# A change to a kernel

A Trainium2 kernel in Tile. Each change is traced through the code before it is run; then its result is given, and at the end why.

## The inputs

From the reference program:

~~~python
D_MODEL = 1024
BATCH = 1
SEQ = 1024
DEPTH = 2
N_MIXERS = 2
GRID_W = 64
Q_BLOCK = 128
EPS = 1e-6
A_HEAD_DIM = 64
A_N_HEADS = D_MODEL // (2 * A_HEAD_DIM)
A_ROT = A_HEAD_DIM // 4
ROPE_THETA_1D = 500000.0
B_HEAD_DIM = 128
B_N_HEADS = D_MODEL // B_HEAD_DIM
B_N_KV = max(1, B_N_HEADS // 4)
B_GROUP = B_N_HEADS // B_N_KV
ROPE_THETA_AXIAL = 10000.0
D_FF = -(-8 * D_MODEL // (3 * 256)) * 256
N_A_LAYERS = (DEPTH + 1) // 2
N_B_LAYERS = DEPTH // 2
kernel_name = "hybrid_diffattn_axialgqa_adaln_encoder"
_drawn_inputs = setup_inputs
def setup_inputs(seed: int = 0) -> dict:
    key = jax.random.key(seed)
    ks = jax.random.split(key, 24)
    f32 = jnp.float32
    D = D_MODEL
    nrm = lambda k, shape, s: jax.random.normal(k, shape, f32) * s
    b_qkv_out = B_N_HEADS * B_HEAD_DIM + 2 * B_N_KV * B_HEAD_DIM
    return {
        "x": nrm(ks[0], (BATCH, SEQ, D), 1.0),
        "c": nrm(ks[1], (BATCH, D), 1.0),
        "ada_w": nrm(ks[2], (DEPTH, D, 6 * D), 0.5 * D ** -0.5),
        "ada_b": nrm(ks[3], (DEPTH, 6 * D), 0.01),
        "norm1_g": 1.0 + nrm(ks[4], (DEPTH, D), 0.02),
        "norm2_g": 1.0 + nrm(ks[5], (DEPTH, D), 0.02),
        "a_w_qkv": nrm(ks[6], (N_A_LAYERS, D, 3 * D), D ** -0.5),
        "a_w_o": nrm(ks[7], (N_A_LAYERS, D, D), D ** -0.5),
        "a_lam_q1": nrm(ks[8], (N_A_LAYERS, A_HEAD_DIM), 0.1),
        "a_lam_k1": nrm(ks[9], (N_A_LAYERS, A_HEAD_DIM), 0.1),
        "a_lam_q2": nrm(ks[10], (N_A_LAYERS, A_HEAD_DIM), 0.1),
        "a_lam_k2": nrm(ks[11], (N_A_LAYERS, A_HEAD_DIM), 0.1),
        "a_subln_g": 1.0 + nrm(ks[12], (N_A_LAYERS, 2 * A_HEAD_DIM), 0.02),
        "b_w_qkv": nrm(ks[13], (N_B_LAYERS, D, b_qkv_out), D ** -0.5),
        "b_w_o": nrm(ks[14], (N_B_LAYERS, B_N_HEADS * B_HEAD_DIM, D), (B_N_HEADS * B_HEAD_DIM) ** -0.5),
        "b_qnorm_g": 1.0 + nrm(ks[15], (N_B_LAYERS, B_HEAD_DIM), 0.02),
        "b_knorm_g": 1.0 + nrm(ks[16], (N_B_LAYERS, B_HEAD_DIM), 0.02),
        "f_w_in": nrm(ks[17], (DEPTH, D, 2 * D_FF), D ** -0.5),
        "f_w_out": nrm(ks[18], (DEPTH, D_FF, D), D_FF ** -0.5),
        "final_g": 1.0 + nrm(ks[19], (D,), 0.02),
    }
def setup_inputs(seed=0):
    import zlib
    import numpy as np
    out = dict(_drawn_inputs(seed))
    spreads = {}
    factors = {'ada_b': 3.309,
     'norm1_g': 8.0,
     'norm2_g': 6.912,
     'a_lam_q1': 6.535,
     'a_lam_k1': 8.0,
     'a_lam_q2': 64.0,
     'a_subln_g': 8.0,
     'b_qnorm_g': 8.0,
     'b_knorm_g': 8.0,
     'final_g': 8.307,
     'a_lam_k2': 8.0}
    for name, (base, spread) in spreads.items():
        noise = np.random.default_rng([zlib.crc32(name.encode()), seed]).standard_normal(out[name].shape)
        drawn = base * np.exp(spread * noise) if base else spread * noise
        out[name] = __import__('jax').numpy.asarray(drawn.astype(out[name].dtype))
    for name, factor in factors.items():
        out[name] = (out[name] * factor).astype(out[name].dtype)
    return out
~~~

## The kernel

This version passes the check below. Parts that the changes do not touch are left out, as marked.

~~~python
import numpy as np
import concourse.bass as bass
import concourse.tile as tile
from concourse import mybir
from concourse.masks import make_identity
F32 = mybir.dt.float32
F32R = mybir.dt.float32r
AF = mybir.ActivationFunctionType
ALU = mybir.AluOpType
AX = mybir.AxisListType
P = 128
S = 1024
D = 1024
KT = 8
NF = 22
CH = 512
EPS = 1e-6
WAHEAD = 150
SAHEAD = 60
L1_STEP = 2.6
FMAX = 3.40281e38
PSUM = bass.MemoryType.PSUM
C_ADAB = 0
C_N1 = 96
C_N2 = 112
C_FG = 128
C_C = 136
C_SUB = 144
C_QG = 145
C_KG = 146
C_LAM = 148
C_END = C_LAM
SH_A = [i ^ 8 if i < 16 else i for i in range(32)]
SH_B = [i ^ 16 for i in range(32)]
class Trunk:
    def __init__(self, tc, a, out):
        self.tc, self.nc, self.a, self.out = tc, tc.nc, a, out
        self.cnt = 0
        self.wlo = None
    def nm(self, s):
        self.cnt += 1
        return f"{s}_{self.cnt}"
    def t(self, pool, tag, shape=None, dt=F32):
        return pool.tile(list(shape or [P, S]), dt, tag=tag, name=self.nm(tag))
    def hslot(self, dt=F32R):
        return self.t(self.hp, "h", [P, CH], dt)
    def hpair(self):
        return (self.hslot(), self.hslot())
    def bank(self, tag):
        return self.t(self.banks[tag], tag, [P, CH])
    def weights(self, src, n=S, dst=None, raw=None):
        nc = self.nc
        if raw is None:
            raw = self.t(self.wp, "wraw")
        nc.sync.dma_start(out=raw[:, :n], in_=src)
        if dst is None:
            dst = self.t(self.wp, "whi", dt=F32R), self.t(self.wp, "wlo", dt=F32R)
        hi, lo = dst
        with self.tc.high_priority(offset=WAHEAD):
            self.split(hi[:, :n], lo[:, :n], raw[:, :n], self.wlo)
        return hi, lo
    def split(self, hi, lo, src, eng=None):
        self.nc.scalar.copy(out=hi, in_=src)
        (eng or self.nc.vector).tensor_tensor(out=lo, in0=src, in1=hi.bitcast(F32), op=ALU.subtract)
    def mm3(self, ps, w, xs, n, w0=0, first=True, last=True):
        whi, wlo = w
        mm = self.nc.tensor.matmul
        for k in range(n):
            ws = slice((w0 + k) * P, (w0 + k + 1) * P)
            xh, xl = xs[k]
            mm(ps, lhsT=whi[:, ws], rhs=xh, start=first and k == 0, stop=False)
            mm(ps, lhsT=whi[:, ws], rhs=xl, start=False, stop=False)
            mm(ps, lhsT=wlo[:, ws], rhs=xh, start=False, stop=last and k == n - 1)
    def ada_steps(self, layer, j, dst, pool, tag, apool):
        nc = self.nc
        box = {}
        def step(kt):
            w = self.t(pool, tag)
            nc.sync.dma_start(out=w, in_=self.a["ada_w"][layer, kt * P:(kt + 1) * P, j * D:(j + 1) * D])
            if kt == 0:
                box["acc"] = self.t(apool, "acc")
            if pool is self.wp:
                dst = box["acc"] if kt == 0 else w
                nc.scalar.activation(out=dst, in_=w, func=AF.Copy, scale=self.cond[:, kt:kt + 1])
                if kt:
                    nc.gpsimd.tensor_tensor(out=box["acc"], in0=box["acc"], in1=w, op=ALU.add)
            else:
                self.ada_acc(box["acc"], w, kt)
        def fin():
            ps = self.bank("M")
            self.rowsum(ps, box["acc"], 8)
            self.ada_out(ps, dst, layer, j, 0, 8)
        return [lambda kt=kt: step(kt) for kt in range(8)] + [fin]
    def ada_acc(self, acc, w, kt):
        sc = self.cond[:, kt:kt + 1]
        if kt == 0:
            self.nc.vector.tensor_scalar(out=acc, in0=w, scalar1=sc, scalar2=None, op0=ALU.mult)
        else:
            self.nc.vector.scalar_tensor_tensor(out=acc, in0=w, scalar=sc, in1=acc, op0=ALU.mult, op1=ALU.add)
    def ada_out(self, ps, dst, layer, j, d0, n):
        b = C_ADAB + layer * 48 + j * 8 + d0
        self.nc.vector.tensor_tensor(out=dst[:, d0:d0 + n], in0=ps[:, :n], in1=self.sm[:, b:b + n], op=ALU.add)
    def make_a(self, dst, g_col, scale):
        self.nc.vector.scalar_tensor_tensor(out=dst, in0=scale, scalar=1.0, in1=g_col, op0=ALU.add, op1=ALU.mult)
    def norm_acc(self, pool, x, d, box, eng=None, n=CH):
        nc = self.nc
        sq = self.t(pool, "sq" if d else "sqa", [P, CH])
        nc.scalar.activation(out=sq[:, :n], in_=x, func=AF.Square)
        if d == 0:
            box["sq"] = sq
        else:
            (eng or nc.gpsimd).tensor_tensor(out=box["sq"][:, :n], in0=box["sq"][:, :n], in1=sq[:, :n], op=ALU.add)
    def rowsum(self, ps, sq, n=4):
        for i in range(n):
            self.nc.tensor.matmul(ps[:, i:i + 1], lhsT=sq[:, i * P:(i + 1) * P], rhs=self.ones[:, 0:1], start=True, stop=True)
    def bcast(self, ps, r, n=4):
        nc = self.nc
        hi = self.t(self.sp, "rhi", [P, 4], F32R)
        lo = self.t(self.sp, "rlo", [P, 4], F32R)
        nc.vector.tensor_copy(out=hi[:, :n], in_=r)
        nc.vector.tensor_tensor(out=lo[:, :n], in0=r, in1=hi[:, :n].bitcast(F32), op=ALU.subtract)
        for i in range(n):
            o = ps[:, i * P:(i + 1) * P]
            nc.tensor.matmul(o, lhsT=hi[:, i:i + 1].to_broadcast([P, P]), rhs=self.identr, start=True, stop=False)
            nc.tensor.matmul(o, lhsT=lo[:, i:i + 1].to_broadcast([P, P]), rhs=self.identr, start=False, stop=True)
    def norm_rb(self, sq, n=4):
        nc = self.nc
        ps = self.bank("A")
        self.rowsum(ps, sq, n)
        v = self.t(self.sp, "v8", [P, 4])
        nc.vector.tensor_scalar(out=v[:, :n], in0=ps[:, :n], scalar1=1.0 / D, scalar2=EPS, op0=ALU.mult, op1=ALU.add)
        r = self.t(self.sp, "r8", [P, 4])
        nc.gpsimd.tensor_tensor(out=r[:, :n], in0=v[:, :n], in1=self.nhalf[:, :n], op=ALU.pow)
        self.bcast(ps, r[:, :n], n)
        return ps
    def norm_apply(self, pool, xs, rb, av, bv, hs):
        nc = self.nc
        def step(d):
            u = self.t(pool, "nt", [P, CH])
            b = bv[:, d:d + 1]
            nc.vector.scalar_tensor_tensor(out=u, in0=xs[d], scalar=av[:, d:d + 1], in1=rb, op0=ALU.mult, op1=ALU.mult)
            hi, lo = hs[d] = self.hpair()
            nc.scalar.activation(out=hi, in_=u, func=AF.Identity, bias=b, scale=1.0)
            nc.vector.scalar_tensor_tensor(out=lo, in0=u, scalar=b, in1=hi.bitcast(F32), op0=ALU.add, op1=ALU.subtract)
        return [lambda d=d: step(d) for d in range(KT)]
    def rope(self, pool, tag, z, cos, sin, mask, out, eng=None):
        nc = self.nc
        sh = self.t(pool, tag)
        nc.vector.stream_shuffle(sh, z, mask)
        eng = eng or nc.vector
        nc.gpsimd.tensor_tensor(out=z, in0=z, in1=cos, op=ALU.mult)
        eng.tensor_tensor(out=sh, in0=sh, in1=sin, op=ALU.mult)
        eng.tensor_tensor(out=out, in0=z, in1=sh, op=ALU.add)
    def split_halves(self, q):
        r = []
        for c in range(2):
            hl = self.hpair()
            self.split(hl[0], hl[1], q[:, c * CH:(c + 1) * CH])
            r.append(hl)
        return r
# ... lines 161 to 186 left out
    def v_natural(self, vp, vt):
        nc = self.nc
        hi = self.t(vp, "v", dt=F32R)
        lo = self.t(vp, "v", dt=F32R)
        for half in range(2):
            ps = self.bank("T")
            for i in range(4):
                k = half * 4 + i
                nc.tensor.transpose(ps[:, i * P:(i + 1) * P], vt[:, k * P:(k + 1) * P], self.ident)
            cs = slice(half * CH, half * CH + CH)
            self.split(hi[:, cs], lo[:, cs], ps)
        return hi, lo
    def p_tiles(self, pp):
        return [(self.t(pp, "pt", [P, 4, 256], F32R), self.t(pp, "pt", [P, 4, 256], F32R)) for _ in range(2)]
    def p_transpose(self, w, pt, qb):
        nc = self.nc
        for half in range(2):
# ... lines 204 to 209 left out
            self.split(hi[:, :, qb * P:(qb + 1) * P], lo[:, :, qb * P:(qb + 1) * P], src)
    def av(self, v, pt, ps):
        mm = self.nc.tensor.matmul
        vh, vl = v
        for k in range(KT):
            ks = slice(k * P, (k + 1) * P)
            hi, lo = pt[k // 4][0][:, k % 4, :], pt[k // 4][1][:, k % 4, :]
            mm(ps, lhsT=vh[:, ks], rhs=hi, start=(k == 0), stop=False)
            mm(ps, lhsT=vl[:, ks], rhs=hi, start=False, stop=False)
            mm(ps, lhsT=vh[:, ks], rhs=lo, start=False, stop=(k == KT - 1))
    def attention(self, units, fills, part1, part2, after, depth=2):
        st = [part1(*un) for un in units[:depth]]
        late = None
# ... lines 223 to 236 left out
    def run(self):
        tc, nc, a = self.tc, self.nc, self.a
        with tc.tile_pool(name="cp", bufs=1) as cp, tc.tile_pool(name="sp", bufs=2) as sp, \
                tc.tile_pool(name="wp", bufs=2) as wp, \
                tc.tile_pool(name="hp", bufs=50) as hp, \
                tc.tile_pool(name="pss", bufs=2, space=PSUM) as pss, \
                tc.tile_pool(name="pst", bufs=2, space=PSUM) as pst, \
                tc.tile_pool(name="psa", bufs=1, space=PSUM) as psa, \
                tc.tile_pool(name="psm", bufs=1, space=PSUM) as psm:
            self.cp, self.sp, self.wp, self.hp, self.pss = cp, sp, wp, hp, pss
            self.banks = {"T": pst, "A": psa, "M": psm}
            sm = self.sm = cp.tile([P, C_END], F32, name="sm")
            nc.sync.dma_start(out=sm, in_=a["small"])
            self.ident = cp.tile([P, P], F32, name="ident")
            make_identity(nc, self.ident)
            self.identr = cp.tile([P, P], F32R, name="identr")
            nc.vector.tensor_copy(out=self.identr, in_=self.ident)
            self.ones = cp.tile([P, 1], F32, name="ones")
            nc.vector.memset(self.ones, 1.0)
            self.nhalf = cp.tile([P, 8], F32, name="nhalf")
            nc.vector.memset(self.nhalf, -0.5)
            self.cond = cp.tile([P, 8], F32, name="cond")
            nc.scalar.activation(out=self.cond, in_=sm[:, C_C:C_C + 8], func=AF.Silu)
            self.mods = [[cp.tile([P, 8], F32, name=f"mod{i}_{j}") for j in range(6)] for i in range(2)]
            self.avec = [[cp.tile([P, 8], F32, name=f"a{i}_{j}") for j in range(2)] for i in range(2)]
            o_dram = [self.dram(f"o{i}") for i in range(2)]
            x_dram = self.dram("xs")
            hs, proj0 = self.start()
            ow = self.layer0_attn(hs, proj0, o_dram[0])
            hs = self.ffn(0, ow, x_dram)
            ow = self.layer1_attn(hs, o_dram[1], x_dram)
            self.ffn(1, ow, None)
    def dram(self, name):
        return self.tc.dram_tile([KT, P, S], F32, name=name)
    def start(self):
        nc, a = self.nc, self.a
        m, av = self.mods[0], self.avec[0][0]
        hs = [[None] * KT, [None] * KT]
        S0, S1 = self.t(self.pss, "S"), self.t(self.pss, "S")
        accs = [[S0[:, :CH], S0[:, CH:]], [S1[:, :CH], S1[:, CH:]], [self.bank("T"), None]]
        with self.tc.tile_pool(name="st", bufs=2) as st, self.tc.tile_pool(name="stx", bufs=4) as stx, \
                self.tc.tile_pool(name="stw", bufs=1) as stw, \
                self.tc.tile_pool(name="sta", bufs=4) as sta:
# ... lines 280 to 295 left out
            def norm(c, rows):
                for d in range(KT):
                    ps = self.bank("AT"[d % 2])
                    for i in range(4):
                        nc.tensor.transpose(ps[:, i * P:(i + 1) * P], rows[i][:, d * P:(d + 1) * P], self.ident)
                    xs[c][d] = self.hslot(F32)
                    nc.scalar.copy(out=xs[c][d], in_=ps)
            def load_ada(q):
                for j in (1, 0):
                    aq[q, j] = w = self.t(sta, "aq", [P, 8, 256])
                    c0 = j * D + q * 256
                    nc.sync.dma_start(out=w, in_=a["ada_w"][0, :, c0:c0 + 256].rearrange("(k p) n -> p k n", p=P))
# ... lines 308 to 351 left out
        self.w0 = ws[2]
        return hs, accs
    def lam(self, tp):
        nc, cp, sm = self.nc, self.cp, self.sm
        raw = self.t(tp, "tmp")
# ... lines 357 to 360 left out
        s = cp.tile([P, 2], F32, name="lams")
        nc.vector.tensor_reduce(out=s, in_=pr, op=ALU.add, axis=AX.X)
        e = cp.tile([P, 2], F32, name="lame")
        nc.scalar.activation(out=e, in_=s, func=AF.Exp)
        lam = cp.tile([P, 4], F32, name="lam")
# ... lines 366 to 375 left out
        self.subg = cp.tile([P, 1], F32, name="subg")
        nc.vector.tensor_scalar(out=self.subg, in0=sm[:, C_SUB:C_SUB + 1], scalar1=0.8, scalar2=None, op0=ALU.mult)
    def layer0_attn(self, hs, tiles, od):
        nc, tc, a = self.nc, self.tc, self.a
        m = self.mods[0]
        self.wlo = nc.gpsimd
        with tc.tile_pool(name="a_tab", bufs=1, reuse_waits="tile") as tab, \
                tc.tile_pool(name="a_v", bufs=2, reuse_waits="tile") as vp, \
                tc.tile_pool(name="a_tmp", bufs=3, reuse_waits="tile") as tp, \
                tc.tile_pool(name="a_e", bufs=5, reuse_waits="tile") as ep, \
                tc.tile_pool(name="a_p", bufs=6, reuse_waits="tile") as pp:
# ... lines 387 to 392 left out
            def rope_fin(h, i, z):
                self.rope(tp, "tmp", z, cos, sin, SH_A, z, nc.gpsimd if h else None)
                ready[h, i] = self.pack_k(z) if i else self.pack_q(z)
            def evac(i, z, c, ps):
                nc.scalar.activation(out=z[:, c * CH:(c + 1) * CH], in_=ps, func=AF.Copy, scale=0.125 if i == 0 else 1.0)
            def qkv_steps(h):
                box = {}
                def mm(i, c):
                    if c == 0:
                        box["w"] = self.weights(a["wqkvA"][h * 3 + i])
                        box["z"] = self.t(tab, "vz") if i == 2 else self.t(tp, "tmp")
                    ps = self.bank("M")
                    self.mm3(ps, box["w"], hs[c], KT)
                    evac(i, box["z"], c, ps)
                    if c == 1:
                        if i < 2:
                            rope_fin(h, i, box["z"])
                        else:
                            vt[h] = box["z"]
                return [lambda i=i, c=c: mm(i, c) for i in range(3) for c in range(2)]
# ... lines 413 to 416 left out
                        tiles[i][c] = self.bank("M")
# ... lines 418 to 423 left out
            vs = {0: self.v_natural(vp, vt[0])}
            ada = []
            for j in (2, 4, 3):
                ada += self.ada_steps(0, j, m[j], self.wp, "wraw", tab)
            fills = []
            wo = self.wo = OutProj(self, a["woA"], od, a["xT"], m[2])
            for h in range(8):
                f = qkv_steps(h + 1) if h < 7 else wo.part_a()
                e = ada[h * 4:(h + 1) * 4]
                for u in range(8):
# ... lines 434 to 437 left out
            def part1(h, u):
                if u % 4 == 0:
                    s4[h, u // 4] = self.t(self.sp, "s4", [P, 4])
                return self.diff_scores(ready[h, 0], ready[h, 1], u, ep, s4[h, u // 4])
            def part2(h, u, w):
                if u % 2 == 0:
                    pts[0] = self.p_tiles(pp)
                self.p_transpose(w, pts[0], u % 2)
# ... lines 446 to 482 left out
        with self.tc.high_priority(offset=SAHEAD):
# ... lines 484 to 488 left out
        nc, sp = self.nc, self.sp
        o = self.t(tp, "tmp")
        nc.scalar.copy(out=o[:, :CH], in_=ps)
# ... lines 492 to 509 left out
    def layer1_attn(self, hs, od, xsrc):
        nc, tc, a = self.nc, self.tc, self.a
        m = self.mods[1]
        with tc.tile_pool(name="b_tab", bufs=1, reuse_waits="tile") as tab, \
                tc.tile_pool(name="b_v", bufs=2, reuse_waits="tile") as vp, \
                tc.tile_pool(name="b_tmp", bufs=4, reuse_waits="tile") as tp, \
                tc.tile_pool(name="b_e", bufs=3, reuse_waits="tile") as ep, \
                tc.tile_pool(name="b_p", bufs=6, reuse_waits="tile") as pp:
# ... lines 518 to 520 left out
            ks, vs, qs, vt = {}, {}, {}, {}
            def steps(idx, kind, n, reload=False, bank=None):
                box = {}
                def mm(c):
# ... lines 525 to 541 left out
                    if c == 1:
                        fin()
                def fin():
                    if kind == "v":
                        vt[n] = box["z"]
                        return
                    ps = self.bank("M")
                    self.rowsum(ps, box["sq"], 8)
                    ss = self.t(self.sp, "qss", [P, 8])
                    nc.vector.tensor_scalar(out=ss, in0=ps[:, :8], scalar1=1.0 / 128, scalar2=EPS, op0=ALU.mult, op1=ALU.add)
                    r = self.t(self.sp, "qr", [P, 8])
                    nc.gpsimd.tensor_tensor(out=r, in0=ss, in1=self.nhalf, op=ALU.pow)
                    q = box["sq"]
                    self.rope(ep, "e", box["z"], cos, sin, SH_B, q)
                    if kind == "k":
                        for c in range(2):
                            rb = self.bank("M")
                            self.bcast(rb, r[:, c * 4:c * 4 + 4])
                            cs = slice(c * CH, c * CH + CH)
                            nc.vector.tensor_tensor(out=q[:, cs], in0=q[:, cs], in1=rb, op=ALU.mult)
                        ks[n] = self.split_halves(q)
                    else:
                        nc.vector.tensor_scalar(out=r, in0=r, scalar1=128.0 ** -0.5, scalar2=None, op0=ALU.mult)
                        qs[n] = (self.split_halves(q), r)
# ... lines 566 to 580 left out
            for i, f in enumerate(proj):
                fills[int(i * L1_STEP)].append(f)
            p0 = int(17 * L1_STEP) + 1
            for i, f in enumerate(wo.part_a()):
                fills[p0 + i * (64 - p0) // 16].append(f)
            units = [(h, u) for h in range(8) for u in range(8)]
            pts = {}
            def part1(h, u):
                return self.gqa_scores(qs[h], ks[h // 4], u, ep)
            def part2(h, u, w):
                if u % 2 == 0:
                    pts[0] = self.p_tiles(pp)
                self.p_transpose(w, pts[0], u % 2)
# ... lines 594 to 613 left out
        ps = self.t(self.pss, "S")
# ... lines 615 to 622 left out
        sm = self.t(self.sp, "sum1", [P, 1])
        with self.tc.high_priority(offset=SAHEAD):
# ... lines 625 to 630 left out
    def ffn(self, layer, wo, xdst):
        nc, tc, a = self.nc, self.tc, self.a
        m = self.mods[layer]
        gate2 = m[5]
        groups = [range(0, 6), range(6, 12), range(12, 17), range(17, 22)]
        with tc.tile_pool(name="n1", bufs=2, reuse_waits="tile") as npool, \
                tc.tile_pool(name="gp", bufs=24, reuse_waits="tile") as gp, \
                tc.tile_pool(name="gf", bufs=2, reuse_waits="tile") as gfp, \
                tc.tile_pool(name="gfa", bufs=1, reuse_waits="tile") as gfa, \
                tc.tile_pool(name="aw", bufs=2, reuse_waits="tile") as awp:
            self.make_a(self.avec[layer][1], self.sm[:, C_N2 + layer * 8:C_N2 + layer * 8 + 8], m[4])
            hs = [None, None]
            xs = wo.xs
            hs = [[None] * KT, [None] * KT]
            todo = []
            for c in range(2):
                sq = wo.part_b(npool, gp, c, todo)
                todo = self.norm_apply(npool, xs[c], self.norm_rb(sq), self.avec[layer][1], m[3], hs[c])
            for s in todo:
                s()
            ada = []
            if layer == 0:
                for i, j in ((0, 5), (1, 1), (1, 0), (1, 2), (1, 4), (1, 3), (1, 5)):
                    ada += self.ada_steps(i, j, self.mods[i][j], awp, "aw", gfa)
            na = 0
            for gi, fs in enumerate(groups):
                gs = [[], []]
                lead = 2 if gi == 0 else 0
                for c in range(2 if lead else 0):
                    for f in fs[:lead]:
                        self.ffn_in(layer, f, c, self.w_in(layer, f), hs, gs, gp, gfp)
                for f in fs[lead:]:
                    w = self.w_in(layer, f)
                    for c in range(2):
                        self.ffn_in(layer, f, c, w, hs, gs, gp, gfp)
                    want = min((f + 1) * len(ada) // 20, len(ada))
                    while na < want:
                        ada[na]()
                        na += 1
                last = gi == len(groups) - 1
                src = lambda d: self.weights(a["w_out"][layer, d, :, fs[0] * P:(fs[-1] + 1) * P], len(fs) * P)
                if not last:
                    for d in range(KT):
                        w = src(d)
                        for c in range(2):
                            self.ffn_out(w, gs[c], d, gate2, xs[c][d])
                    continue
                if layer == 0:
                    self.make_a(self.avec[1][0], self.sm[:, C_N1 + 8:C_N1 + 16], self.mods[1][1])
                hn = [[None] * KT, [None] * KT]
                todo = [lambda: None] * KT
                parts = [(0, 0, CH), (1, 0, CH)] if layer == 0 else [(0, 0, CH), (1, 0, CH // 2), (1, CH // 2, CH)]
                for c, n0, n1 in parts:
                    box = {}
                    n = n1 - n0
                    xc = [x[:, n0:n1] for x in xs[c]]
                    gc = [(hi[:, n0:n1], lo[:, n0:n1]) for hi, lo in gs[c]]
                    cs = slice(c * CH + n0, c * CH + n1)
                    for d in range(KT):
                        self.ffn_out(src(d), gc, d, gate2, xc[d], n)
                        if layer == 0:
                            nc.sync.dma_start(out=xdst[d, :, cs], in_=xc[d])
                        self.norm_acc(npool, xc[d], d, box, nc.vector if layer and d == KT - 1 else None, n)
                        if todo:
                            todo.pop(0)()
                    rb = self.norm_rb(box["sq"], n // P)
                    if layer == 0:
                        todo = self.norm_apply(npool, xs[c], rb, self.avec[1][0], self.mods[1][0], hn[c])
                    else:
                        todo = [lambda d=d, n=n, cs=cs, rb=rb, x=xc[d]: self.final(npool, x, rb, d, n, cs) for d in range(KT)]
                for s in todo:
                    s()
        return hn
    def final(self, pool, x, rb, d, n, cs):
        t = self.t(pool, "nt", [P, CH])
        self.nc.vector.scalar_tensor_tensor(out=t[:, :n], in0=x, scalar=self.sm[:, C_FG + d:C_FG + d + 1], in1=rb[:, :n], op0=ALU.mult, op1=ALU.mult)
        self.nc.sync.dma_start(out=self.out[d, :, cs], in_=t[:, :n])
    def w_in(self, layer, f):
        return [self.weights(self.a["w_in"][layer, 2 * f + i]) for i in range(2)]
    def ffn_in(self, layer, f, c, w, hs, gs, gp, gfp):
        nc = self.nc
        ps = self.t(self.pss, "S")
        for i in range(2):
            self.mm3(ps[:, i * CH:(i + 1) * CH], w[i], hs[c], KT)
        g = self.t(gfp, "gf", [P, CH])
        hi, lo = self.t(gp, "g", [P, CH], F32R), self.t(gp, "g", [P, CH], F32R)
        nc.scalar.activation(out=g, in_=ps[:, :CH], func=AF.Silu)
        nc.vector.tensor_tensor(out=g, in0=g, in1=ps[:, CH:], op=ALU.mult)
        self.split(hi, lo, g)
        gs[c].append((hi, lo))
    def ffn_out(self, w, gs, d, gate2, x, n=CH):
        ps = self.bank(("T", "T", "M")[d % 3])[:, :n]
        self.mm3(ps, w, gs, len(gs))
        self.nc.vector.scalar_tensor_tensor(out=x, in0=ps, scalar=gate2[:, d:d + 1], in1=x, op0=ALU.mult, op1=ALU.add)
class OutProj:
    def __init__(self, tr, w, od, xsrc, gate):
        self.tr, self.w, self.od, self.xsrc, self.gate = tr, w, od, xsrc, gate
        self.xs = [[None] * KT, [None] * KT]
        self.os = [[None] * 8, [None] * 8]
    def store(self, h, c, o):
        tr = self.tr
        if h < 7:
            tr.nc.sync.dma_start(out=self.od[h, :, c * CH:(c + 1) * CH], in_=o)
        else:
            self.os[c][h] = tr.hpair()
            tr.split(*self.os[c][h], o)
    def load(self, h):
        tr = self.tr
        f = tr.t(tr.wp, "wraw")
        tr.nc.sync.dma_start(out=f, in_=self.od[h])
        for c in range(2):
            self.os[c][h] = tr.hpair()
            tr.split(*self.os[c][h], f[:, c * CH:(c + 1) * CH])
    def acc(self, w, c, d, h0, n):
        tr = self.tr
        ps = tr.bank("M" if h0 == 0 else ("T", "T", "M")[d % 3])
        tr.mm3(ps, w, self.os[c][h0:h0 + n], n)
        x = self.xs[c][d]
        tr.nc.vector.scalar_tensor_tensor(out=x, in0=ps, scalar=self.gate[:, d:d + 1], in1=x, op0=ALU.mult, op1=ALU.add)
    def part_a(self):
        tr = self.tr
        def step(d, c):
            if c == 0:
                if d == 0:
                    for h in range(4):
                        self.load(h)
                if d in (2, 3):
                    self.load(d + 2)
                self.wa = tr.weights(self.w[d, :, :CH], CH)
            self.xs[c][d] = tr.hslot(F32)
            tr.nc.sync.dma_start(out=self.xs[c][d], in_=self.xsrc[d, :, c * CH:(c + 1) * CH])
            self.acc(self.wa, c, d, 0, 4)
        return [lambda d=d, c=c: step(d, c) for d in range(KT) for c in range(2)]
    def part_b(self, npool, gp, c, todo):
        tr = self.tr
        if c == 0:
            self.ws = []
            for d in range(KT):
                dst = tr.t(gp, "g", [P, CH], F32R), tr.t(gp, "g", [P, CH], F32R)
                self.ws.append(tr.weights(self.w[d, :, CH:], CH, dst))
        box = {}
        for d in range(KT):
            self.acc(self.ws[d], c, d, 4, 4)
            tr.norm_acc(npool, self.xs[c][d], d, box)
            if todo:
                todo.pop(0)()
        return box["sq"]
def _tiles(w):
    k, n = w.shape
    return w.reshape(k // P, P, n // P, P).transpose(2, 1, 0, 3).reshape(n // P, P, k)
def _rope_tables():
    f32 = np.float32
    def angles(pos, half, theta):
        freqs = (f32(theta) ** (-np.arange(half, dtype=f32) / f32(half))).astype(f32)
        ang = pos.astype(f32)[:, None] * freqs[None, :]
        return np.cos(ang).astype(f32).T, np.sin(ang).astype(f32).T
    t = np.arange(S)
    ta = np.zeros((2, P, S), f32)
    ta[0] = 1.0
    c, s = angles(t, 8, 500000.0)
    for b in (0, 64):
        ta[0, b:b + 8] = c
        ta[0, b + 8:b + 16] = c
        ta[1, b:b + 8] = -s
        ta[1, b + 8:b + 16] = s
    tb = np.zeros((2, P, S), f32)
    for half, pos in ((0, t // 64), (1, t % 64)):
        c, s = angles(pos, 32, 10000.0)
        for q in range(2):
            b = half * 64 + q * 32
            tb[0, b:b + 16] = c[q * 16:q * 16 + 16]
            tb[0, b + 16:b + 32] = c[q * 16:q * 16 + 16]
            tb[1, b:b + 16] = -s[q * 16:q * 16 + 16]
            tb[1, b + 16:b + 32] = s[q * 16:q * 16 + 16]
    return ta, tb
def _perm_b():
    p = []
    for half in range(2):
        for q in range(2):
            b = half * 64 + q * 16
            p += list(range(b, b + 16)) + list(range(b + 32, b + 48))
    return np.array(p)
def _pack(inputs):
    g = {k: np.asarray(v) for k, v in inputs.items()}
    f32 = np.float32
    arr = {}
# ... lines 817 to 829 left out
    arr["w_out"] = np.stack([_tiles(g["f_w_out"][i]) for i in range(2)])
    ta, tb = _rope_tables()
    arr["ropeA"], arr["ropeB"] = ta, tb
    sm = np.zeros((P, C_END), f32)
# ... lines 834 to 846 left out
def kernel(**inputs):
# ... lines 848 to 851 left out
    aps = {k: nc.dram_tensor(f"in_{k}", v.shape, mybir.dt.from_np(v.dtype), kind="ExternalInput").ap() for k, v in arrays.items()}
    out = nc.dram_tensor("out_t", (KT, P, S), F32, kind="ExternalOutput").ap()
# ... lines 854 to 859 left out
~~~

## The check

Each version is built for the chip and then run in the instruction-level simulator with its race detector on. The run must end, and the outputs must be finite and agree with the reference within bounds. A version can fail by a data race, a semaphore race, a deadlock, NaN or inf, wrong values, a read of memory that it has not written, or a refusal by the build. The simulator fills memory that was never written with NaN and refuses most reads of bytes that still belong to an earlier tile. Tile gives a tile its slot at its first write; tiles of one tag take their slots in the order in which the code first writes them, while other ready work may be reordered; a deadlock over slots is found when the kernel is built.

## Change 1, to the kernel above

~~~diff
--- before.py
+++ after.py
@@ -15,7 +15,11 @@
 NF = 22
 CH = 512
 EPS = 1e-6
-WAHEAD = 150
+WAHEAD = 60
+FT = 8
+LEAD = 2
+RP = 4
+RAW = 5
 SAHEAD = 60
 L1_STEP = 2.6
 FMAX = 3.40281e38
@@ -91,6 +95,23 @@
             self.rowsum(ps, box["acc"], 8)
             self.ada_out(ps, dst, layer, j, 0, 8)
         return [lambda kt=kt: step(kt) for kt in range(8)] + [fin]
+    def ada_half(self, layer, j, dst, pool, half):
+        nc = self.nc
+        box = {}
+        c0 = j * D + half * CH
+        def step(kt):
+            w = self.w_tile(self.a["ada_w"][layer, kt * P:(kt + 1) * P, c0:c0 + CH])
+            if kt == 0:
+                box["acc"] = self.t(pool, "acc", [P, CH])
+            acc = box["acc"]
+            nc.scalar.activation(out=w if kt else acc, in_=w, func=AF.Copy, scale=self.cond[:, kt:kt + 1])
+            if kt:
+                nc.gpsimd.tensor_tensor(out=acc, in0=acc, in1=w, op=ALU.add)
+        def fin():
+            ps = self.bank("M")
+            self.rowsum(ps, box["acc"], 4)
+            self.ada_out(ps, dst, layer, j, 4 * half, 4)
+        return [lambda kt=kt: step(kt) for kt in range(8)] + [fin]
     def ada_acc(self, acc, w, kt):
         sc = self.cond[:, kt:kt + 1]
         if kt == 0:
@@ -104,7 +125,7 @@
         self.nc.vector.scalar_tensor_tensor(out=dst, in0=scale, scalar=1.0, in1=g_col, op0=ALU.add, op1=ALU.mult)
     def norm_acc(self, pool, x, d, box, eng=None, n=CH):
         nc = self.nc
-        sq = self.t(pool, "sq" if d else "sqa", [P, CH])
+        sq = self.t(pool, "ft", [P, CH])
         nc.scalar.activation(out=sq[:, :n], in_=x, func=AF.Square)
         if d == 0:
             box["sq"] = sq
@@ -136,7 +157,7 @@
     def norm_apply(self, pool, xs, rb, av, bv, hs):
         nc = self.nc
         def step(d):
-            u = self.t(pool, "nt", [P, CH])
+            u = self.t(pool, "ft", [P, CH])
             b = bv[:, d:d + 1]
             nc.vector.scalar_tensor_tensor(out=u, in0=xs[d], scalar=av[:, d:d + 1], in1=rb, op0=ALU.mult, op1=ALU.mult)
             hi, lo = hs[d] = self.hpair()
@@ -237,13 +258,12 @@
     def run(self):
         tc, nc, a = self.tc, self.nc, self.a
         with tc.tile_pool(name="cp", bufs=1) as cp, tc.tile_pool(name="sp", bufs=2) as sp, \
-                tc.tile_pool(name="wp", bufs=2) as wp, \
                 tc.tile_pool(name="hp", bufs=50) as hp, \
                 tc.tile_pool(name="pss", bufs=2, space=PSUM) as pss, \
                 tc.tile_pool(name="pst", bufs=2, space=PSUM) as pst, \
                 tc.tile_pool(name="psa", bufs=1, space=PSUM) as psa, \
                 tc.tile_pool(name="psm", bufs=1, space=PSUM) as psm:
-            self.cp, self.sp, self.wp, self.hp, self.pss = cp, sp, wp, hp, pss
+            self.cp, self.sp, self.hp, self.pss = cp, sp, hp, pss
             self.banks = {"T": pst, "A": psa, "M": psm}
             sm = self.sm = cp.tile([P, C_END], F32, name="sm")
             nc.sync.dma_start(out=sm, in_=a["small"])
@@ -261,10 +281,12 @@
             self.avec = [[cp.tile([P, 8], F32, name=f"a{i}_{j}") for j in range(2)] for i in range(2)]
             o_dram = [self.dram(f"o{i}") for i in range(2)]
             x_dram = self.dram("xs")
-            hs, proj0 = self.start()
-            ow = self.layer0_attn(hs, proj0, o_dram[0])
+            with tc.tile_pool(name="wp0", bufs=2) as self.wp:
+                hs, proj0 = self.start()
+                ow = self.layer0_attn(hs, proj0, o_dram[0])
             hs = self.ffn(0, ow, x_dram)
-            ow = self.layer1_attn(hs, o_dram[1], x_dram)
+            with tc.tile_pool(name="wp1", bufs=2, reuse_waits="tile") as self.wp:
+                ow = self.layer1_attn(hs, o_dram[1], x_dram)
             self.ffn(1, ow, None)
     def dram(self, name):
         return self.tc.dram_tile([KT, P, S], F32, name=name)
@@ -423,13 +445,13 @@
                     vt[0] = z
             vs = {0: self.v_natural(vp, vt[0])}
             ada = []
-            for j in (2, 4, 3):
+            for j in (2, 4, 3, 5):
                 ada += self.ada_steps(0, j, m[j], self.wp, "wraw", tab)
             fills = []
             wo = self.wo = OutProj(self, a["woA"], od, a["xT"], m[2])
             for h in range(8):
                 f = qkv_steps(h + 1) if h < 7 else wo.part_a()
-                e = ada[h * 4:(h + 1) * 4]
+                e = ada[h * 36 // 7:(h + 1) * 36 // 7]
                 for u in range(8):
                     n, k = len(f), len(e)
                     fills.append(f[-(-u * n // 8):-(-(u + 1) * n // 8)] + e[u * k // 8:(u + 1) * k // 8])
@@ -580,6 +602,11 @@
             fills = [[] for _ in range(64)]
             for i, f in enumerate(proj):
                 fills[int(i * L1_STEP)].append(f)
+            ada = []
+            for j in (2, 4, 3, 5):
+                ada += self.ada_steps(1, j, m[j], self.wp, "wraw", tab)
+            for i, f in enumerate(ada):
+                fills[4 + i * 44 // 36].append(f)
             p0 = int(17 * L1_STEP) + 1
             for i, f in enumerate(wo.part_a()):
                 fills[p0 + i * (64 - p0) // 16].append(f)
@@ -628,99 +655,231 @@
             nc.vector.reciprocal(out=sm, in_=sm)
         nc.gpsimd.tensor_scalar(out=e, in0=e, scalar1=sm, scalar2=0.0, op0=ALU.mult, op1=ALU.add)
         return e
+    def norm_parts(self, ft, bslot, tmp, xs, rb, av, bv, c, h0, ops):
+        nc = self.nc
+        h1 = {}
+        def h_of(d, h):
+            u = self.t(ft, "ft", [P, CH])
+            nc.vector.scalar_tensor_tensor(out=u, in0=xs[d], scalar=av[:, d:d + 1], in1=rb, op0=ALU.mult, op1=ALU.mult)
+            nc.scalar.activation(out=h, in_=u, func=AF.Identity, bias=bv[:, d:d + 1], scale=1.0)
+            return h
+        def put(i, f, eng=None):
+            hi, lo = bslot(), bslot()
+            self.split(hi, lo, f, eng)
+            ops[i].append((hi, lo))
+        def comb(i, a, b, op, eng=None, eng2=None):
+            t = self.t(ft, "ft", [P, CH])
+            (eng or nc.vector).tensor_tensor(out=t, in0=a, in1=b, op=op)
+            return lambda: put(i, t, eng2)
+        def step0(d):
+            h0[d] = h_of(d, bslot(F32))
+            if d < 4:
+                put(2, h0[d])
+            else:
+                comb(4, h0[d], h0[d - 4], ALU.subtract)()
+        def step1(d):
+            e, f = h_of(d, self.t(ft, "ft", [P, CH])), h_of(d + 4, tmp())
+            comb(3, e, f, ALU.subtract)()
+            put(5, f)
+            comb(6, h0[d], e, ALU.add, nc.gpsimd, nc.gpsimd)()
+            h1[d] = f
+        def step2(d):
+            f = h1[d]
+            p1 = comb(1, h0[d], f, ALU.add, nc.gpsimd)
+            p7 = comb(7, h0[d + 4], f, ALU.add)
+            p1()
+            p7()
+        if c == 0:
+            return [lambda d=d: step0(d) for d in (0, 4, 1, 5, 2, 6, 3, 7)]
+        return [lambda d=d: step1(d) for d in range(4)] + [lambda d=d: step2(d) for d in range(4)]
+    def w_tile(self, src):
+        raw = self.t(self.rw, "raw", [P, CH])
+        self.nc.sync.dma_start(out=raw, in_=src)
+        return raw
+    def w_pair(self):
+        return self.t(self.rp, "whi", [P, CH], F32R), self.t(self.rp, "wlo", [P, CH], F32R)
+    def w_split(self, src):
+        hi, lo = self.w_pair()
+        raw = self.w_tile(src)
+        with self.tc.high_priority(offset=WAHEAD):
+            self.split(hi, lo, raw)
+        return hi, lo
+    def w_operands(self, layer, f):
+        raw = {}
+        def blk(i, j):
+            if (i, j) not in raw:
+                raw[i, j] = self.w_tile(self.a["w_in"][layer, 2 * f + i - 1, :, (j - 1) * CH:j * CH])
+            return raw[i, j]
+        comb = {1: (1, 1, 2, 2, ALU.add, False), 2: (2, 1, 2, 2, ALU.add, True), 5: (1, 1, 1, 2, ALU.add, False),
+                6: (2, 1, 1, 1, ALU.subtract, False), 7: (1, 2, 2, 2, ALU.subtract, True)}
+        def get(i):
+            hi, lo = self.w_pair()
+            if i in comb:
+                a, b, c, d, op, last = comb[i]
+                x, y = blk(a, b), blk(c, d)
+                t = x if last else y if i == 6 else self.t(self.rw, "raw", [P, CH])
+                with self.tc.high_priority(offset=WAHEAD):
+                    self.nc.gpsimd.tensor_tensor(out=t, in0=x, in1=y, op=op)
+                    self.split(hi, lo, t)
+            else:
+                x = blk(*{3: (1, 1), 4: (2, 2), 8: (1, 2), 9: (2, 1)}[i])
+                with self.tc.high_priority(offset=WAHEAD):
+                    self.split(hi, lo, x)
+            return hi, lo
+        return get
     def ffn(self, layer, wo, xdst):
         nc, tc, a = self.nc, self.tc, self.a
         m = self.mods[layer]
         gate2 = m[5]
-        groups = [range(0, 6), range(6, 12), range(12, 17), range(17, 22)]
-        with tc.tile_pool(name="n1", bufs=2, reuse_waits="tile") as npool, \
-                tc.tile_pool(name="gp", bufs=24, reuse_waits="tile") as gp, \
-                tc.tile_pool(name="gf", bufs=2, reuse_waits="tile") as gfp, \
-                tc.tile_pool(name="gfa", bufs=1, reuse_waits="tile") as gfa, \
-                tc.tile_pool(name="aw", bufs=2, reuse_waits="tile") as awp:
+        with tc.tile_pool(name="hb", bufs=22, reuse_waits="tile") as hb, \
+                tc.tile_pool(name="gp", bufs=8, reuse_waits="tile") as gp, \
+                tc.tile_pool(name="aa", bufs=1, reuse_waits="tile") as aa, \
+                tc.tile_pool(name="rw", bufs=RAW, reuse_waits="tile") as rw, \
+                tc.tile_pool(name="rp", bufs=RP, reuse_waits="tile") as rp, \
+                tc.tile_pool(name="ft", bufs=FT, reuse_waits="tile") as ft:
+            self.rp, self.rw = rp, rw
             self.make_a(self.avec[layer][1], self.sm[:, C_N2 + layer * 8:C_N2 + layer * 8 + 8], m[4])
-            hs = [None, None]
             xs = wo.xs
-            hs = [[None] * KT, [None] * KT]
+            cnt = [0, 0]
+            def wslot():
+                cnt[0] += 1
+                return self.t(gp, "g", [P, CH], F32R) if cnt[0] <= 8 else self.t(hb, "hb", [P, CH], F32R)
+            def bslot(dt=F32R):
+                cnt[1] += 1
+                n = cnt[1]
+                return self.hslot(dt) if n <= 18 or 24 < n <= 40 or 56 < n <= 62 else self.t(hb, "hb", [P, CH], dt)
+            ops = {i: [] for i in range(1, 8)}
+            h0 = {}
             todo = []
             for c in range(2):
-                sq = wo.part_b(npool, gp, c, todo)
-                todo = self.norm_apply(npool, xs[c], self.norm_rb(sq), self.avec[layer][1], m[3], hs[c])
+                sq = wo.part_b(ft, wslot, c, todo)
+                todo = self.norm_parts(ft, bslot, lambda: self.t(gp, "g", [P, CH]), xs[c], self.norm_rb(sq), self.avec[layer][1], m[3], c, h0, ops)
+            for s in todo[:4]:
+                s()
+            late = todo[4:]
+            ada = []
+            if layer == 0:
+                for i, j in ((1, 1), (1, 0)):
+                    for half in range(2):
+                        ada += self.ada_half(i, j, self.mods[i][j], aa, half)
+            gs = [[], []]
+            unit = {}
+            tt = nc.vector.tensor_tensor
+            f_tile = lambda: self.t(ft, "ft", [P, CH])
+            flip = [0]
+            def prod(i, get):
+                n = flip[0] % 7
+                flip[0] += 1
+                if n < 4:
+                    if n % 2 == 0:
+                        unit["S"] = self.t(self.pss, "S")
+                    ps = unit["S"][:, n % 2 * CH:(n % 2 + 1) * CH]
+                else:
+                    ps = self.bank("TTA"[n - 4])
+                self.mm3(ps, get(i), ops[i], 4)
+                return ps
+            def add(t, ps):
+                tt(out=t, in0=t, in1=ps, op=ALU.add)
+            def plain(f, c):
+                get = self.w_operands(layer, f)
+                ps = self.t(self.pss, "S")
+                for h, (i, j) in enumerate((((5, 2), (8, 4)), ((2, 2), (4, 4))) if c == 0 else (((5, 5), (3, 3)), ((9, 3), (2, 5)))):
+                    o = ps[:, h * CH:(h + 1) * CH]
+                    self.mm3(o, get(i[0]), ops[i[1]], 4, last=False)
+                    self.mm3(o, get(j[0]), ops[j[1]], 4, first=False)
+                g = f_tile()
+                nc.scalar.activation(out=g, in_=ps[:, :CH], func=AF.Silu)
+                glu(c, g, ps[:, CH:])
+            def glu(c, x, y):
+                hi, lo = self.t(gp, "g", [P, CH], F32R), self.t(gp, "g", [P, CH], F32R)
+                tt(out=x, in0=x, in1=y, op=ALU.mult)
+                self.split(hi, lo, x)
+                gs[c].append((hi, lo))
+            def fast(f, mid):
+                get = self.w_operands(layer, f)
+                gate1, up1, gate0, up0 = (f_tile() for _ in range(4))
+                nc.scalar.copy(out=gate1, in_=prod(3, get))
+                p = prod(1, get)
+                nc.scalar.copy(out=gate0, in_=p)
+                tt(out=up1, in0=gate1, in1=p, op=ALU.add)
+                mid()
+                p = prod(5, get)
+                tt(out=gate0, in0=gate0, in1=p, op=ALU.subtract)
+                add(gate1, p)
+                nc.scalar.activation(out=gate1, in_=gate1, func=AF.Silu)
+                add(up1, prod(6, get))
+                if ada:
+                    ada.pop(0)()
+                add(gate0, prod(7, get))
+                p = prod(2, get)
+                tt(out=up1, in0=up1, in1=p, op=ALU.subtract)
+                nc.scalar.copy(out=up0, in_=p)
+                p = prod(4, get)
+                add(gate0, p)
+                add(up0, p)
+                if ada:
+                    ada.pop(0)()
+                nc.scalar.activation(out=gate0, in_=gate0, func=AF.Silu)
+                glu(1, gate1, up1)
+                glu(0, gate0, up0)
+            def w_out(p, h):
+                return self.w_split(a["w_out"][layer, p, h])
+            def out(p):
+                cur = [gs[0][:], gs[1][:]]
+                gs[0].clear(), gs[1].clear()
+                def go():
+                    for h in range(4):
+                        w = w_out(p, h)
+                        for d in (2 * h, 2 * h + 1):
+                            for c in range(2):
+                                self.ffn_out(w, cur[c], d, gate2, xs[c][d])
+                return go
+            for c in range(2):
+                for f in range(LEAD):
+                    plain(f, c)
+                if c == 0:
+                    for s in late:
+                        s()
+            pend = out(0)
+            for f in range(LEAD, NF - 1):
+                fast(f, pend or (lambda: None))
+                pend = out(f // 2) if f % 2 else None
+            for c in range(2):
+                plain(NF - 1, c)
+            if layer == 0:
+                self.make_a(self.avec[1][0], self.sm[:, C_N1 + 8:C_N1 + 16], self.mods[1][1])
+            hn = [[None] * KT, [None] * KT]
+            todo = [lambda: None] * KT
+            ws = [w_out(NF // 2 - 1, h) for h in range(4)]
+            parts = [(0, 0, CH), (1, 0, CH)] if layer == 0 else [(0, 0, CH), (1, 0, CH // 2), (1, CH // 2, CH)]
+            for c, n0, n1 in parts:
+                box = {}
+                n = n1 - n0
+                xc = [x[:, n0:n1] for x in xs[c]]
+                gc = [(hi[:, n0:n1], lo[:, n0:n1]) for hi, lo in gs[c]]
+                cs = slice(c * CH + n0, c * CH + n1)
+                for d in range(KT):
+                    self.ffn_out(ws[d // 2], gc, d, gate2, xc[d], n)
+                    if layer == 0:
+                        nc.sync.dma_start(out=xdst[d, :, cs], in_=xc[d])
+                    self.norm_acc(ft, xc[d], d, box, nc.vector if layer and d == KT - 1 else None, n)
+                    if todo:
+                        todo.pop(0)()
+                rb = self.norm_rb(box["sq"], n // P)
+                if layer == 0:
+                    todo = self.norm_apply(ft, xs[c], rb, self.avec[1][0], self.mods[1][0], hn[c])
+                else:
+                    todo = [lambda d=d, n=n, cs=cs, rb=rb, x=xc[d]: self.final(ft, x, rb, d, n, cs) for d in range(KT)]
             for s in todo:
                 s()
-            ada = []
-            if layer == 0:
-                for i, j in ((0, 5), (1, 1), (1, 0), (1, 2), (1, 4), (1, 3), (1, 5)):
-                    ada += self.ada_steps(i, j, self.mods[i][j], awp, "aw", gfa)
-            na = 0
-            for gi, fs in enumerate(groups):
-                gs = [[], []]
-                lead = 2 if gi == 0 else 0
-                for c in range(2 if lead else 0):
-                    for f in fs[:lead]:
-                        self.ffn_in(layer, f, c, self.w_in(layer, f), hs, gs, gp, gfp)
-                for f in fs[lead:]:
-                    w = self.w_in(layer, f)
-                    for c in range(2):
-                        self.ffn_in(layer, f, c, w, hs, gs, gp, gfp)
-                    want = min((f + 1) * len(ada) // 20, len(ada))
-                    while na < want:
-                        ada[na]()
-                        na += 1
-                last = gi == len(groups) - 1
-                src = lambda d: self.weights(a["w_out"][layer, d, :, fs[0] * P:(fs[-1] + 1) * P], len(fs) * P)
-                if not last:
-                    for d in range(KT):
-                        w = src(d)
-                        for c in range(2):
-                            self.ffn_out(w, gs[c], d, gate2, xs[c][d])
-                    continue
-                if layer == 0:
-                    self.make_a(self.avec[1][0], self.sm[:, C_N1 + 8:C_N1 + 16], self.mods[1][1])
-                hn = [[None] * KT, [None] * KT]
-                todo = [lambda: None] * KT
-                parts = [(0, 0, CH), (1, 0, CH)] if layer == 0 else [(0, 0, CH), (1, 0, CH // 2), (1, CH // 2, CH)]
-                for c, n0, n1 in parts:
-                    box = {}
-                    n = n1 - n0
-                    xc = [x[:, n0:n1] for x in xs[c]]
-                    gc = [(hi[:, n0:n1], lo[:, n0:n1]) for hi, lo in gs[c]]
-                    cs = slice(c * CH + n0, c * CH + n1)
-                    for d in range(KT):
-                        self.ffn_out(src(d), gc, d, gate2, xc[d], n)
-                        if layer == 0:
-                            nc.sync.dma_start(out=xdst[d, :, cs], in_=xc[d])
-                        self.norm_acc(npool, xc[d], d, box, nc.vector if layer and d == KT - 1 else None, n)
-                        if todo:
-                            todo.pop(0)()
-                    rb = self.norm_rb(box["sq"], n // P)
-                    if layer == 0:
-                        todo = self.norm_apply(npool, xs[c], rb, self.avec[1][0], self.mods[1][0], hn[c])
-                    else:
-                        todo = [lambda d=d, n=n, cs=cs, rb=rb, x=xc[d]: self.final(npool, x, rb, d, n, cs) for d in range(KT)]
-                for s in todo:
-                    s()
         return hn
     def final(self, pool, x, rb, d, n, cs):
-        t = self.t(pool, "nt", [P, CH])
+        t = self.t(pool, "ft", [P, CH])
         self.nc.vector.scalar_tensor_tensor(out=t[:, :n], in0=x, scalar=self.sm[:, C_FG + d:C_FG + d + 1], in1=rb[:, :n], op0=ALU.mult, op1=ALU.mult)
         self.nc.sync.dma_start(out=self.out[d, :, cs], in_=t[:, :n])
-    def w_in(self, layer, f):
-        return [self.weights(self.a["w_in"][layer, 2 * f + i]) for i in range(2)]
-    def ffn_in(self, layer, f, c, w, hs, gs, gp, gfp):
-        nc = self.nc
-        ps = self.t(self.pss, "S")
-        for i in range(2):
-            self.mm3(ps[:, i * CH:(i + 1) * CH], w[i], hs[c], KT)
-        g = self.t(gfp, "gf", [P, CH])
-        hi, lo = self.t(gp, "g", [P, CH], F32R), self.t(gp, "g", [P, CH], F32R)
-        nc.scalar.activation(out=g, in_=ps[:, :CH], func=AF.Silu)
-        nc.vector.tensor_tensor(out=g, in0=g, in1=ps[:, CH:], op=ALU.mult)
-        self.split(hi, lo, g)
-        gs[c].append((hi, lo))
     def ffn_out(self, w, gs, d, gate2, x, n=CH):
         ps = self.bank(("T", "T", "M")[d % 3])[:, :n]
-        self.mm3(ps, w, gs, len(gs))
+        self.mm3(ps, w, gs, 2, w0=d % 2 * 2)
         self.nc.vector.scalar_tensor_tensor(out=x, in0=ps, scalar=gate2[:, d:d + 1], in1=x, op0=ALU.mult, op1=ALU.add)
 class OutProj:
     def __init__(self, tr, w, od, xsrc, gate):
@@ -761,13 +920,16 @@
             tr.nc.sync.dma_start(out=self.xs[c][d], in_=self.xsrc[d, :, c * CH:(c + 1) * CH])
             self.acc(self.wa, c, d, 0, 4)
         return [lambda d=d, c=c: step(d, c) for d in range(KT) for c in range(2)]
-    def part_b(self, npool, gp, c, todo):
+    def part_b(self, npool, slot, c, todo):
         tr = self.tr
         if c == 0:
             self.ws = []
             for d in range(KT):
-                dst = tr.t(gp, "g", [P, CH], F32R), tr.t(gp, "g", [P, CH], F32R)
-                self.ws.append(tr.weights(self.w[d, :, CH:], CH, dst))
+                dst = slot(), slot()
+                raw = tr.w_tile(self.w[d, :, CH:])
+                with tr.tc.high_priority(offset=WAHEAD):
+                    tr.split(*dst, raw)
+                self.ws.append(dst)
         box = {}
         for d in range(KT):
             self.acc(self.ws[d], c, d, 4, 4)
@@ -827,7 +989,8 @@
     arr["woB"] = _tiles(g["b_w_o"][0])
     wi = np.stack([_tiles(g["f_w_in"][i]) for i in range(2)])
     arr["w_in"] = wi.reshape(2, 2, NF, P, D).transpose(0, 2, 1, 3, 4).reshape(2, 2 * NF, P, D)
-    arr["w_out"] = np.stack([_tiles(g["f_w_out"][i]) for i in range(2)])
+    wo = np.stack([_tiles(g["f_w_out"][i]) for i in range(2)]).reshape(2, 4, 2, P, NF // 2, 2 * P)
+    arr["w_out"] = wo.transpose(0, 4, 1, 3, 2, 5).reshape(2, NF // 2, 4, P, CH)
     ta, tb = _rope_tables()
     arr["ropeA"], arr["ropeB"] = ta, tb
     sm = np.zeros((P, C_END), f32)
~~~

### Trace

1. Hunks in diff order.
- Constants: WAHEAD 60, FT=8, LEAD=2, RP=4, RAW=5.
- `ada_half`: half-width modulation, tags "raw" and "acc", bank M.
- `norm_acc`, `norm_apply`, `final`: tags "sq", "sqa", "nt" become "ft".
- `run`: `wp` becomes `wp0` (start and layer 0 attention) and `wp1` (layer 1 attention).
- Layer 0 attention: j=5 added, slices `h * 36 // 7`. Layer 1 attention: j=2,4,3,5 added, new "acc" in `tab`.
- `norm_parts`, `w_tile`, `w_pair`, `w_split`, `w_operands`: seven operand sets and weight combinations.
- `ffn`: pools hb 22, gp 8, aa 1, rw 5, rp 4, ft 8; seven-product scheme; `ffn_out` uses `w0=d % 2 * 2`.
- `part_b`: takes a `slot` function. `_pack`: new w_out layout.

2. Algebra. Call the inputs B11 (low k, c=0), B12 (low, c=1), B21 (high, c=0), B22 (high, c=1). From `step0`: ops2=B11, ops4=B21-B11. From `step1`: ops3=B12-B22, ops5=B22, ops6=B11+B12. From `step2`: ops1=B11+B22, ops7=B21+B22. The weights give 1=A11+A22, 2=A21+A22, 3=A11, 4=A22, 5=A11+A12, 6=A21-A11, 7=A12-A22. These are Strassen's seven products. In `fast`, gate1=M3+M5, up1=M3+M1+M6-M2, gate0=M1-M5+M7+M4, up0=M2+M4. All four match C12, C22, C11, C21.

3. Do in-place combinations spoil a block that is read later? The order is 3,1,5,6,7,2,4. Product 6 writes its result over (1,1), last used there. Product 7 overwrites (1,2), last used there. Product 2 overwrites (2,1), which 6 has already read. (2,2) is intact for 4. The code order of reads precedes each overwrite, and Tile tracks those accesses.

4. `plain`. c=0 gate: (A11+A12)B11 + A12(B21-B11) = A11B11+A12B21. c=0 up: (A21+A22)B11 + A22(B21-B11). c=1 gate: (A11+A12)B22 + A11(B12-B22). c=1 up: get(9)=A21 is used before get(2) overwrites (2,1), then (A21+A22)B22. All are right. The first `mm3` has `last=False`, the second `first=False`: one start at k=0 and one stop at k=3 per half of S. Each half is its own 2 KiB bank, so the start of one does not clear the other's bits (the Trainium skill, PSUM page: a first matmul clears its own bank).

5. w_out layout. `_tiles` gives [d, p, kt*128+n]. Reshape (2,4,2,P,11,256) splits d=2h+dd and kt=2p+k. The transpose puts [layer, p, h, partition, dd, 256]. `w0=d % 2 * 2` with n=2 picks dd's two blocks. At p=10, h=3, d=7 this is blocks 2 and 3, which are kt 20 and 21. `ws[d // 2]` agrees.

6. Group bookkeeping. After the lead, gs holds f=0,1, and `out(0)` copies the lists before clearing. f=3 makes `out(1)` and f=19 makes `out(9)`; f=20 runs that in `mid`. gs then holds 20, then 21 from `plain`. `NF // 2 - 1` = 10 is the last weight group. No group is lost or doubled.

7. hp slots. At entry xs holds 16 and os heads 4 to 7 hold 16. bslot n=1..18 take hp: 50. n=25..40 come after `part_b(c=1)` has finished with os, so 16 slots have been freed: 50 again. n=57..62 need six more. By `step2(2)` the combs have read h0[0],[4],[1],[5],[2],[6], exactly the six h0 tiles that sit in hp (n=1,4,7,10,13,16). n=57..60 belong to `step2(2)`, 61 and 62 to `step2(3)`. The count closes with none spare.

8. hb slots. `wslot` takes 8 in gp and 8 in hb. n=19..24 bring hb to 14, n=41..48 to 22 at most. n=49..56 use the eight of the output weights, whose last reader is `part_b(c=1)`. n=63,64 need two: h0[3] (n=19) and h0[7] (n=22). Would p7's slots be needed before those are read? `p1 = comb(...)` and `p7 = comb(...)` both emit their adds before `p1()` and `p7()`, so both h0 tiles are dead first.

9. gp slots. The eight weight tiles die after `part_b`. `tmp()` takes 4 for h1. `plain(0,0)` and `plain(1,0)` take 4: full. `late` finishes h1, then c=1's lead takes 4. In `fast(2)`, `mid()` reads all eight before `glu` writes. Through f=3 eight are held, and f=4's `mid` empties them again. No later write is needed to release an earlier tile.

10. rw, five slots. In `fast` the blocks (1,1),(2,2) live, plus t for product 1; `mid` adds one passing raw at a time. Product 5 holds (1,1),(2,2),(1,2) plus t; product 6 brings (2,1) after t's split can finish. An ada tile adds one beside (2,2),(1,2),(2,1). The peak is five at most. rp: one pair at a time, and the final `ws` holds four pairs with four slots, nothing else asking.

11. ft, eight slots: four in `fast`; a `box["sq"]` plus one or two passing tiles in the norms. PSUM: flip mod 7 makes the products of each `fast` S,S,S,S,T,T,A; each is drained before the bank is reused. Bank A for c=0's rb is read by the eight `step0` pops inside `part_b(c=1)`, before the second `norm_rb`; c=1's rb is read by `todo[:4]`. The order holds.

12. Tag "ft" in `start`: any callers of `norm_acc` or `norm_apply` there are in left-out lines (280-295, 308-351), so whether two sums are held in a two-slot pool cannot be seen. With one sum and a passing tile, two slots suffice.

13. Modulations. Layer 0: h=6 ends at 36 of 36, h=7 gets `ada[36:41]`, empty; m[5] is written before `ffn`. ffn(0) has 4*9=36 steps and 19 `fast` calls pop 38, so mods[1][0] and [1][1] finish before `make_a`. `ada_half` writes columns `4 * half` to +4 with bias at `b`, which already includes `d0`. Layer 1: the last step is at 4+35*44//36=46; m[2]'s nine end at index 13, before `part_a` at p0=45. `pool is self.wp` holds with wp1, so the GpSimd accumulate is used, SBUF only.

14. Space in bytes per partition. ffn: hp 102400, hb 45056, gp 16384, aa 2048, rw 10240, rp 16384, ft 16384: 208896. Layer 0 attention: hp 102400, wp 24576, a_v 8192, a_tmp 12288, a_e 20480, a_p 24576, and tab with cos, sin, vz, acc 16384: 208896 as well, with the same cp and sp. So ffn reaches a total that the passing kernel already appears to reach (tab's cos and sin lines are not printed). The printed cp tiles are about 2.4 KB and sp about 0.5 KB, under about 212,800 in all. Layer 1 attention is 102400+24576+61440+tab, which leaves 20480 for tab at that same total.

15. Operand legality. GpSimd operations read raw, ft, hb or h tiles, never PSUM. VectorE operations with `ps` or `rb` have one PSUM input. The ScalarE copies from PSUM write SBUF. `h0` is F32 and matmul operands are F32R outputs of `split`, as the builder already takes.

16. Numerics. Strassen sums of a few operands roughly double magnitudes before fp32 cancellation; with hi/lo splitting this costs a small factor of rounding error and produces no inf.

17. Weighing. No fault was found. The riskiest access is the write of n=63,64 and 57..62 into full pools, closed by the two `comb` calls standing before `p1()`. What remains open is the "ft" rename inside the unseen part of `start`, and rounding. The forecast is a pass.

Verdict before the run: it passes the check (chance of passing: 85 in 100).

### Result

The version passed the check.

## Why change 1 passed

A near version deadlocked:

~~~text
DeadlockException: Deadlock detected!
Tile hb_1615_7495 (needed by I-7497, InstTensorCopy from kernel.py::67) is waiting for a slot of tag 'hb' of pool 'hb' (bufs=22); all of that tag's slots are held by hb_1537_7315, hb_1538_7316, hb_1544_7342, hb_1545_7343, hb_1585_7435, hb_1586_7436, hb_1592_7449, hb_1593_7450, hb_1594_7453, hb_1595_7454, hb_1597_7459, hb_1598_7460, hb_1601_7467, hb_1602_7468, hb_1603_7471, hb_1604_7472, hb_1607_7479, hb_1608_7480, hb_1609_7483, hb_1610_7484, hb_1613_7491, hb_1614_7492.
[cut]
~~~

From that version to this one:

~~~diff
--- before.py
+++ after.py
@@ -748,5 +748,5 @@
                 cnt[1] += 1
                 n = cnt[1]
-                return self.hslot(dt) if n <= 18 or 24 < n <= 40 else self.t(hb, "hb", [P, CH], dt)
+                return self.hslot(dt) if n <= 18 or 24 < n <= 40 or 56 < n <= 62 else self.t(hb, "hb", [P, CH], dt)
             ops = {i: [] for i in range(1, 8)}
             h0 = {}
@@ -755,6 +755,7 @@
                 sq = wo.part_b(ft, wslot, c, todo)
                 todo = self.norm_parts(ft, bslot, lambda: self.t(gp, "g", [P, CH]), xs[c], self.norm_rb(sq), self.avec[layer][1], m[3], c, h0, ops)
-            for s in todo:
+            for s in todo[:4]:
                 s()
+            late = todo[4:]
             ada = []
             if layer == 0:
@@ -783,5 +784,5 @@
                 get = self.w_operands(layer, f)
                 ps = self.t(self.pss, "S")
-                for h, (i, j) in enumerate((((5, 2), (8, 4)), ((2, 2), (4, 4))) if c == 0 else (((5, 5), (3, 3)), ((2, 5), (9, 3)))):
+                for h, (i, j) in enumerate((((5, 2), (8, 4)), ((2, 2), (4, 4))) if c == 0 else (((5, 5), (3, 3)), ((9, 3), (2, 5)))):
                     o = ps[:, h * CH:(h + 1) * CH]
                     self.mm3(o, get(i[0]), ops[i[1]], 4, last=False)
@@ -837,4 +838,7 @@
                 for f in range(LEAD):
                     plain(f, c)
+                if c == 0:
+                    for s in late:
+                        s()
             pend = out(0)
             for f in range(LEAD, NF - 1):
~~~

The tightest place is the operand slots in `ffn`. `bslot` is called 64 times: 24 in `step0`, 24 in `step1`, 16 in `step2`. In tag `hb`, n=19..24, 41..48 and 49..56 fill all 22 slots. The six `h0` tiles in `hp` (n=1, 4, 7, 10, 13, 16) are last read by the adds of `step2(0)` to `step2(2)`, which stand before `p1()`. `or 56 < n <= 62` sends the next six operands to those freed `hp` slots. Only n=63 and 64 go back to `hb`, where `h0[3]` and `h0[7]` (n=19, 22) are dead by then.

The near version lacks that clause, so n=57..64 all ask for `hb`. Counting the names back, the 22 holders are n=20, 21, 23, 24 and n=41..58, all matmul operands that later products still read. The two slots of `h0[3]` and `h0[7]` had already gone to n=57 and 58, likely because the adds of `step2(3)` ran early. `hb_1615_7495` is n=59, the hi tile of `p7()` in `step2(2)`. The freed `hp` slots cannot serve tag `hb`.

The deciding rule, that a tile waits for a slot of its own tag and pool, is in the message. The counts come from the code. The diff makes two further changes that the message does not concern. It runs `step2` after the `c == 0` lead. It also calls `get(9)` before `get(2)` in `plain`: in the near version `get(2)` wrote A21+A22 over block (2,1) first, so `get(9)` would not have read A21.

The trace in hindsight. The forecast was right. Steps 7 and 8 decided it: hp at 50 of 50, hb at 22 of 22, and n=57..62 on the six freed `h0` slots. The near run confirms the `hb` limit, with all 22 slots held; its message says nothing of the `hp` count, which comes from the code.

Step 15 is false in "matmul operands are F32R outputs of `split`": the new `ada_half` calls `rowsum` with the F32 `acc` and the F32 `self.ones`, a pairing the kernel already used. Its list of what GpSimd reads is also incomplete: the `comb(1, ...)` add reads `f` from `tmp()`, a `gp` tile, and `ada_half` adds into `acc` from `aa`; both are SBUF, so the conclusion stands. Step 13's 38 is the number of chances to pop: with `if ada` only the 36 steps are popped.

Step 12 rested on left-out lines of `start`, step 14 on unprinted tables in `tab`, and step 16 on a guess about magnitudes. The pass settles the "ft" rename, the space and the rounding for this check; it settles nothing about the chip.

To carry over. When long-lived operands are spread over two slot pools by a running counter, number every allocation, list what is live in each pool at each number, and check that each new tile's own tag has a slot whose last reader does not depend on that tile.
